# A change to a kernel

A Trainium2 kernel in raw Bass. Each change is traced through the code before it is run; then its result is given, and at the end why.

## The inputs

From the reference program:

~~~python
D_MODEL = 2048
BATCH = 1
SEQ = 256
DEPTH = 2
CHUNK = 64
Q_BLOCK = 128
MLA_HEADS = 8
MLA_Q_RANK = 512
MLA_KV_RANK = 512
MLA_NOPE = 128
MLA_ROPE = 64
MLA_V = 128
ROPE_THETA = 10000.0
GLA_HEADS = 4
GLA_DK = 128
GLA_DV = 256
GLA_GATE_RANK = 16
GLA_GATE_NORM = 16.0
SGU_BLOCK = 128
SGU_DFF = 2 * D_MODEL
SGU_HALF = SGU_DFF // 2
SGU_GROUPS = 16
SGU_GROUP_DIM = SGU_HALF // SGU_GROUPS
N_EXPERTS = 16
N_GROUPS = 4
EXPERTS_PER_GROUP = N_EXPERTS // N_GROUPS
GROUP_SCORE_K = 2
TOP_K = 2
D_EXPERT = 512
ALPHA = (2.0 * DEPTH) ** 0.25
BETA = (8.0 * DEPTH) ** -0.25
EPS = 1e-6
N_EVEN = (DEPTH + 1) // 2
N_ODD = DEPTH // 2
EVEN_WIDTHS = (MLA_Q_RANK, MLA_KV_RANK, MLA_ROPE,
               GLA_HEADS * GLA_DK, GLA_HEADS * GLA_DK, GLA_HEADS * GLA_DV,
               GLA_GATE_RANK, GLA_HEADS * GLA_DV)
EVEN_SPLITS = tuple(int(c) for c in np.cumsum(EVEN_WIDTHS)[:-1])
EVEN_IN = int(sum(EVEN_WIDTHS))
MIX_WIDTH = MLA_HEADS * MLA_V + GLA_HEADS * GLA_DV
~~~

The reference program's inputs, by name, type and shape:

~~~text
x: float32 [1, 256, 2048]
positions: int32 [1, 256]
ev_w_in: float32 [1, 2048, 4176]
ev_q_norm: float32 [1, 512]
ev_kv_norm: float32 [1, 512]
ev_w_uq: float32 [1, 512, 8, 192]
ev_w_ukv: float32 [1, 512, 8, 256]
ev_w_gk2: float32 [1, 16, 512]
ev_b_gk2: float32 [1, 512]
ev_gla_norm: float32 [1, 256]
ev_w_out: float32 [1, 2048, 2048]
od_w_in: float32 [1, 2048, 4096]
od_sgu_ln_g: float32 [1, 2048]
od_sgu_ln_b: float32 [1, 2048]
od_w_s: float32 [1, 16, 128, 128]
od_b_s: float32 [1, 16, 128]
od_w_out: float32 [1, 2048, 2048]
ln_mix_g: float32 [2, 2048]
ln_mix_b: float32 [2, 2048]
ln_ffn_g: float32 [2, 2048]
ln_ffn_b: float32 [2, 2048]
router_w: float32 [2048, 16]
router_b: float32 [16]
moe_w_gate: float32 [2, 16, 2048, 512]
moe_w_up: float32 [2, 16, 2048, 512]
moe_w_down: float32 [2, 16, 512, 2048]
~~~

## The kernel

This version passes the check below. Parts that the changes do not touch are left out, as marked.

~~~python
from contextlib import ExitStack, contextmanager
import numpy as np
import concourse.bass as bass
from concourse import mybir
ALU = mybir.AluOpType
ACT = mybir.ActivationFunctionType
AX_X = mybir.AxisListType.X
F32 = mybir.dt.float32
F32R = mybir.dt.float32r
I32 = mybir.dt.int32
P = 128
D = 2048
SEQ = 256
TT = SEQ // P
KT = D // P
NB = 512
# ... lines 17 to 19 left out
HEADS, NOPE, ROPE, VD = 8, 128, 64, 128
HALF = ROPE // 2
RANK = 512
GH, GDK, GDV, GRANK = 4, 128, 256, 16
# ... lines 24 to 28 left out
CAP = 64
# ... lines 30 to 63 left out
    seen, group, before = [0, 0, 0], [], []
    for sb in range(SB_END):
# ... lines 66 to 79 left out
GROUP, LANDED = ring()
# ... lines 81 to 134 left out
FILLS = (
    [("gqT", t, "a") for t in range(TT)]
    + [("cqT", t, "v") for t in range(TT)] + [("ckvT", t, "v") for t in range(TT)]
    + [("krT", 0, "a")]
    + [("z", t, "v") for t in range(TT)]
    + [("qr", t, "v") for t in range(TT)]
    + [("qn", i, "a") for i in range(4)]
    + [("suf", t, "a") for t in range(TT)] + [("dec", 0, "a")]
    + [("upd", i, "v") for i in range(8)]
    + [("kn", i, "a") for i in range(4)]
    + [("qrT", i, "a") for i in range(4)]
    + [("ob", i, "v") for i in range(4)]
    + [("s", i, "a") for i in range(6)]
    + [("v", i, "a") for i in range(4)]
# ... lines 149 to 154 stand in the diff
EMPTIED = {}
for _who in "av":
    for _k, (_n, _i, _w) in enumerate([f for f in FILLS if f[2] == _who]):
        EMPTIED[(_n, _i)] = (_who, _k + 1)
def build(nc, A, out):
    with ExitStack() as ctx:
        def sem(name):
            return ctx.enter_context(nc.semaphore(name))
        at = [0]
        def sb(name, shape, dt=F32, offset=None):
            size = 4 * int(np.prod(shape[1:]))
            if offset is None:
                offset = at[0]
                at[0] += (size + 31) // 32 * 32
            return nc.alloc_sbuf_tensor_at(name, shape, dt, offset=base + offset)
        base = (nc.sbuf_base + 63) // 64 * 64
        w_land = sb("w_land", [P, 8, 4 * NB])
        w_lo = sb("w_lo", [P, 8, 4 * NB], F32R, offset=0)
        split_at = at[0] // 2
        w_hi = sb("w_hi", [P, 4, 4 * NB], F32R)
        w_all = sb("w_all", [P, 12, 4 * NB], offset=0)
        X = sb("X", [P, TT, D])
        t_at = at[0]
        T_hi = sb("T_hi", [P, KT * SEQ], F32R)
        T_lo = sb("T_lo", [P, KT * SEQ], F32R)
        rows_at = at[0]
        rows = sb("rows", [P, NBLK, 2, NB])
        x0T = sb("x0T", [P, KT, SEQ], offset=rows_at)
        mix_rows = sb("mix_rows", [MIX, NB], offset=rows_at)
# ... lines 184 to 186 left out
        gains = sb("gains", [P, 2, 4])
# ... lines 188 to 202 left out
        H = sb("H", [P, TT, W_IN], offset=b_at)
        r_at = b_at + TT * W_IN * 4
        cosT = sb("cosT", [P, TT, HALF], offset=r_at)
        sinT = sb("sinT", [P, TT, HALF], offset=r_at + 256)
        ropet = sb("ropet", [P, 4, TT, HALF], offset=r_at + 512)
        posi = sb("posi", [P, TT], I32, offset=r_at + 1536)
        posf = sb("posf", [P, TT], offset=r_at + 1568)
        kr_rot = sb("kr_rot", [P, TT, ROPE], offset=r_at + 2624)
        st_at = r_at + 3136
        att = sb("att", [P, 96], offset=st_at)
        tailT = sb("tailT", [TAIL, SEQ], offset=st_at + 384)
        squares = sb("squares", [P, 2, RANK], offset=st_at + 384 + 4 * SEQ)
        o = [split_at]
        def over(name, shape, where=o):
            t = sb(name, shape, offset=where[0])
            where[0] += 4 * int(np.prod(shape[1:]))
            return t
        sc_at = o[0]
        S0 = over("S0", [P, HEADS, P])
        S1 = over("S1", [P, HEADS, SEQ])
        pT0 = over("pT0", [P, HEADS, P])
        pT1 = over("pT1", [P, HEADS, TT, P])
        states = sb("states", [P, GH, 4, GDV], offset=sc_at)
        qrr = over("qrr", [P, TT, HEADS, ROPE])
        o[0] = 2 * split_at
        qnT = over("qnT", [P, HEADS, SEQ])
# ... lines 229 to 245 stand in the diff
        def moe_buf(name, shape, dt=F32):
            t = sb(name, shape, dt, offset=o3[0])
            o3[0] += (4 * int(np.prod(shape[1:])) + 31) // 32 * 32
            return t
        xg = sb("xg", [P, KT, 4 * CAP], offset=rows_at)
# ... lines 251 to 258 left out
        rt = moe_buf("rt", [P, 2, 4, SEQ])
        early = sb("early", [P, 2, 4 * NB], offset=o3[0] - 4 * 2 * 4 * NB)
        place_r = moe_buf("place_r", [P, TT, 4, 2, CAP], F32R)
        placeT = moe_buf("placeT", [P, 2, SEQ], F32R)
# ... lines 263 to 272 left out
        logitsT = moe_buf("logitsT", [P, SEQ])
# ... lines 274 to 277 left out
        o4 = [b_at]
        UV = over("UV", [P, TT, 2 * D], o4)
        U, V = UV[:, :, 0:D], UV[:, :, D:2 * D]
# ... lines 281 to 287 stand in the diff
        inv_var = small[:, 52:54]
        rstd = small[:, 54:56]
        shift = small[:, 56:58]
# ... lines 291 to 304 left out
        att_filled, att_out_a, att_out_v = sem("att_filled"), sem("att_out_a"), sem("att_out_v")
# ... lines 306 to 313 left out
        x_high, x_low = sem("x_high"), sem("x_low")
# ... lines 315 to 320 left out
        mix_in, mix_scaled, mix_high, mix_low, mix_spread, mix_gained = (sem(n) for n in (
            "mix_in", "mix_scaled", "mix_high", "mix_low", "mix_spread", "mix_gained"))
# ... lines 323 to 326 left out
        landed = [[sem(f"landed{g}{j}") for j in range(4)] for g in range(3)]
# ... lines 328 to 333 left out
        silu_done, h_done = sem("silu_done"), sem("h_done")
        cur_ready, weight_ready, slots_filled, slots_out = (sem(n) for n in (
            "cur_ready", "weight_ready", "slots_filled", "slots_out"))
# ... lines 337 to 342 stand in the diff
        over_landed, over_pe, over_act, over_dve = ([sem(f"over{layer}_{n}") for layer in range(DEPTH)]
                                                    for n in ("landed", "pe", "act", "dve"))
        def ge(eng, s, value):
# ... lines 346 to 351 left out
        def only_overflow(eng, name, layer, read):
            many, hint_at = read
            over, rest = f"{name}_over{layer}", f"{name}_rest{layer}"
            eng.br_lt(many, CAP + 1, on_true=rest, on_false=over).branch_hint(hint_at)
            with nc.body(over, valid_engines=[eng.engine]):
# ... lines 357 to 359 left out
        class Chain:
# ... lines 361 to 365 left out
            def wait(self):
                self.eng.wait_ge(self.s, self.n)
# ... lines 368 to 372 left out
        def land(j, n=NB, h=0):
            return w_land[:, 4 * h + j, 0:4 * n].rearrange("p (c n) -> p c n", c=4)
        def hi(j, n=NB):
            return w_hi[:, j, 0:4 * n].rearrange("p (c n) -> p c n", c=4)
        def lo(j, h, n=NB):
            return w_lo[:, 4 * h + j, 0:4 * n].rearrange("p (c n) -> p c n", c=4)
# ... lines 379 to 396 left out
        class Units:
# ... lines 398 to 409 left out
            def slot(self, q, pos):
                return self.ORDER[self.in_ring(q, pos) % 12]
            def landed(self, q, pos):
# ... lines 413 to 433 left out
        def _(sp):
            def load(g, j, src, n=NB, ring=w_land):
                sp.dma_start(ring[:, 4 * g + j, 0:4 * n], src).then_inc(landed[g][j], 16)
# ... lines 437 to 451 left out
            for b in range(2):
                for j in range(4):
                    if b == 0:
                        sp.wait_ge(used, 4 * IN0_FULL + j + 1)
                    else:
                        sp.wait_ge(att_filled, FILL_AT[(("z", 1), ("qr", 1), ("qn", 1), ("qn", 3))[j]] + 1)
                    if b == 0 and j == 0:
                        sp.dma_start(w_land[0:GRANK, 0, 0:NB], A["ev_w_gk2"][0]).then_inc(landed[0][0], 16)
                        sp.dma_start(w_land[GRANK:GRANK + 1, 0, 0:NB], A["ev_b_gk2"]).then_inc(bias_in, 16)
                        continue
                    load(0, j, w_att[4 * b + j - 1])
            for j in range(4):
                sp.wait_ge(att_filled, FILL_AT[(("kn", 1), ("kn", 3), ("v", 1), ("v", 3))[j]] + 1)
# ... lines 465 to 474 left out
            def experts(layer):
                U = Units(layer)
                number = {}
                def body(q, first, last):
# ... lines 479 to 486 left out
                    def fetch(pos, e, part, j):
# ... lines 488 to 500 left out
                        sp.dma_start(w_all[:, s:s + 2, :].rearrange("p u n -> p (u n)"),
                                     moe_src(layer, number[at_e] if layer and at_e >= 4 else at_e, part, j)) \
                            .then_inc(landed[s // 4][s % 4], 16)
# ... lines 504 to 565 left out
        def _(pool):
            def load_rows(g, b, n):
                if n:
                    pool.wait_ge(rows_used, n)
                for i, v in enumerate((g, b)):
# ... lines 571 to 582 left out
            for dst, src in ((rw[:], A["router_w"]),
                             (rbias[:], A["router_b"].rearrange("(o e) -> o e", o=1).partition_broadcast(P)),
                             (gains[:, 0, :], A["ev_q_norm"][0].rearrange("(t p) -> p t", t=4)),
                             (gains[:, 1, :], A["ev_kv_norm"][0].rearrange("(t p) -> p t", t=4)),
                             (gnorm[:], A["ev_gla_norm"].partition_broadcast(P)),
                             (posi[:], pos_v), (gb[:], A["mix_gb"][0])):
                pool.dma_start(dst, src, allow_slow_non_contiguous=True).then_inc(const_in, 16)
            load_mix(0)
            pool.wait_ge(ident_in, 16)
            first_moe()
            pool.wait_ge(logits_done, 1)
            for dst, src in ((rw[:], A["router_w"]), (gb[:], A["mix_gb"][1])):
                pool.dma_start(dst, src).then_inc(const_in, 16)
# ... lines 596 to 602 left out
        def _(pe):
            def three(dst, hi_l, lo_l, hi_r, lo_r, start, stop):
                pe.matmul(dst, hi_l, hi_r, start=start, stop=False)
                pe.matmul(dst, hi_l, lo_r, start=False, stop=False)
                return pe.matmul(dst, lo_l, hi_r, start=False, stop=stop)
# ... lines 608 to 616 left out
            def gemm_unit(sb, pair, j, n=NB, low=None, halfway=None):
                if low is not None:
                    pe.wait_ge(lo_done_v, low)
                else:
                    wait_low(pe, sb, j)
                h = GROUP[sb] if low is None else pair
# ... lines 623 to 636 left out
            def edge_low():
                k = 4 * GROUP[SB_IN1]
                pe.wait_ge(minus_ready, 1)
                pe.wait_ge(landed[GROUP[SB_IN1]][0], 16 * landed_before(SB_IN1, 0) + 16)
# ... lines 641 to 646 left out
            def edge_block(sb, t0, src, ready):
# ... lines 648 to 655 left out
                def half_unit(j, a):
# ... lines 657 to 659 left out
                    w_low, x_low = lo(j, GROUP[sb]), xT_lo[:, 4 * j:4 * j + 4, a * P:(a + 1) * P]
                    x_high = xT_hi[:, 4 * j:4 * j + 4, a * P:(a + 1) * P]
# ... lines 662 to 714 left out
            def begin(name, i=0):
                k = FILL_AT[(name, i)]
                if k >= 8:
                    emptied(*FILLS[k - 8][:2])
                return bank[bank_of(k)]
# ... lines 720 to 722 left out
            def end(ins):
                ins.then_inc(att_filled, 1)
            for a in range(TT):
                b = begin("gqT", a)
                for h in range(GH):
                    ins = pe.transpose(b[:, h * P:(h + 1) * P], H[:, a, GQ + h * GDK:GQ + (h + 1) * GDK], ident)
                end(ins)
            for w, (name, c0) in enumerate((("cqT", CQ), ("ckvT", CKV))):
                for a in range(TT):
                    b = begin(name, a)
# ... lines 733 to 737 left out
                    end(ins)
            b = begin("krT")
            pe.wait_ge(gemm_out_a, IN0_FULL + 1)
            pe.wait_ge(gemm_out_v, IN0_FULL + 1)
            for a in range(TT):
                for r in (slice(0, ROPE), slice(ROPE, P)):
                    ins = pe.matmul(b[r, a * P:(a + 1) * P], kr_rot[:, a, :], ident, start=True, stop=True)
            end(ins)
            pe.wait_ge(landed[0][0], 16 * 6)
            pe.wait_ge(bias_in, 16)
            pe.wait_ge(lr_ready, 1)
            for a in range(TT):
                b = begin("z", a)
                ins = pe.matmul(b[:], lrT[0:GRANK + 1, a * P:(a + 1) * P], w_land[0:GRANK + 1, 0, 0:NB],
# ... lines 752 to 775 stand in the diff
                end(pe.matmul(b[:], cst("suffix"), lg[:, a, :], start=True, stop=True))
            b = begin("dec")
            for a in range(TT):
                for h in range(GH):
                    ins = pe.matmul(b[:, 2 * (TT * h + a):2 * (TT * h + a) + 2], lg[:, a, h * GDK:(h + 1) * GDK],
                                    cst("chunk_of"), start=True, stop=True)
            end(ins)
            pe.wait_ge(kdec_ready, TT)
            for i in range(0, 8, 2):
                banks = [begin("upd", i + cc) for cc in range(2)]
                for k in range(2):
                    for cc in range(2):
                        c, h = state_of(i + cc, k)
                        r = slice(CHUNK * cc, CHUNK * cc + CHUNK)
                        ins = pe.matmul(banks[cc][:, k * GDV:(k + 1) * GDV], kdec[r, c // 2, h * GDK:(h + 1) * GDK],
                                        H[r, c // 2, GV + h * GDV:GV + (h + 1) * GDV], start=True, stop=True)
                        if k:
                            end(ins)
# ... lines 794 to 801 stand in the diff
                pe.wait_ge(qr_rotated, a + 1)
                for k in range(2):
                    h = 4 * q + 2 * k
                    ins = pe.transpose(b[:, k * P:(k + 1) * P], qrr[:, a, h:h + 2, :].rearrange("p h d -> p (h d)"), ident)
                end(ins)
            emptied("upd", 7)
            emptied("gqT", 1)
            for i in range(4):
                a, q = i // 2, i % 2
                b = begin("ob", i)
                for k in range(2):
                    h = 2 * q + k
                    for cc in range(2):
                        s = slice(a * P + cc * CHUNK, a * P + (cc + 1) * CHUNK)
                        ins = pe.matmul(b[cc * CHUNK:(cc + 1) * CHUNK, k * GDV:(k + 1) * GDV], gqT[:, h, s],
                                        states[:, h, 2 * a + cc, :], start=True, stop=True)
                end(ins)
            emptied("kn", 3)
            emptied("qrT", 3)
            for i in range(0, 6, 2):
                a = 0 if i < 2 else 1
                keys = P * (a + 1)
                banks = [begin("s", i + odd) for odd in range(2)]
                for k, h in enumerate(heads_in(i)):
# ... lines 826 to 828 left out
                    for odd, r in enumerate((slice(0, ROPE), slice(ROPE, P))):
                        ins = pe.matmul(banks[odd][:, k * keys:(k + 1) * keys], qrT[r, h // 2, a * P:(a + 1) * P],
                                        krT[r, 0:keys], start=False, stop=True)
# ... lines 832 to 845 stand in the diff
                for k in range(4):
                    if i < 2:
                        src = S0[:, 4 * i + k, :]
# ... lines 849 to 852 left out
                end(ins)
            emptied("pT", 5)
            emptied("v", 3)
            for i in range(4):
                a, q = i // 2, i % 2
                b = begin("o", i)
# ... lines 859 to 864 left out
                end(ins)
# ... lines 866 to 917 left out
            def route_tokens(layer):
# ... lines 919 to 937 left out
                for a in range(TT):
                    dst = bank[0][:, 64 + 32 * a:64 + 32 * a + NEXP]
# ... lines 940 to 946 left out
            def gather(Q, n, qs=range(8), down_rows=None):
                for q in qs:
                    if down_rows is None and q == 2:
                        pe.wait_ge(counts_taken, Q // NQUAD + 1)
                    if down_rows is None:
                        pe.wait_ge(x_low, 8 * (Q // NQUAD) + 2 * (q // 2) + 2)
# ... lines 953 to 956 left out
                    for c in range(2):
                        t = 2 * q + c
                        dst = bank[1 + q % 3][:, c * 4 * CAP:c * 4 * CAP + n * CAP].rearrange("p (e s) -> p e s", e=n)
# ... lines 960 to 979 left out
            def experts(layer):
# ... lines 981 to 983 left out
                def body(q, first, last):
                    Q = NQUAD * layer + q
                    def two_units(pos, dst, cols, start, stop, again=False):
# ... lines 987 to 989 left out
                        else:
                            pe.wait_ge(*U.landed(q, pos))
                        for c in range(4):
                            if in_halves and c == 2:
                                pe.wait_ge(*U.landed(q, pos))
# ... lines 995 to 1030 left out
                    def turn(e):
# ... lines 1032 to 1056 left out
                    def pair_down(k, between=lambda: None):
                        pos = 44 + 2 * k
                        pe.wait_ge(y_lo_done, 8 * Q + 3 + k)
                        pe.wait_ge(*U.landed(q, pos))
# ... lines 1061 to 1075 left out
                    def last_block():
# ... lines 1077 to 1081 left out
                        pe.wait_ge(*U.landed(q, 50))
# ... lines 1083 to 1124 left out
                    def down_wide(pos, e, following):
# ... lines 1126 to 1133 left out
                        pe.wait_ge(*U.landed(q, pos))
# ... lines 1135 to 1139 left out
                        pe.wait_ge(*U.landed(q, pos + 2))
# ... lines 1141 to 1297 left out
        def _(act):
            chain = Chain(act, chain_a)
            def split(sb, n=NB, js=range(4), h=None, count=None):
                for j in js:
# ... lines 1302 to 1305 left out
                    act.wait_ge(landed[h][j], 16 * before + 16)
                    ge(act, used, 4 * sb if count is None and sb == SB_IN1 else 4 * (sb - 1) + j + 1)
                    act.copy(w_hi[:, j, 0:4 * n], w_land[:, 4 * h + j, 0:4 * n]).then_inc(hi_done, 1)
# ... lines 1309 to 1333 left out
            def router_tokens(layer, q):
                for a in range(TT):
                    act.wait_ge(r_filled, 8 * layer + 2 * q + a + 1)
                    act.copy(rt[:, q % 2, :, a * P:(a + 1) * P], bank[4 + a][:].rearrange("p (c s) -> p c s", c=4)) \
                        .then_inc(r_out, 1)
            def out_blocks(layer, sb0):
                split(sb0 + 1)
                for b in range(1, NBLK):
# ... lines 1342 to 1344 left out
                    if b == 1:
                        act.copy(ident_r[:], ident).then_inc(ident_ready, 1)
                        act.copy(fold_r[:], cst("fold")).then_inc(fold_ready, 1)
# ... lines 1348 to 1352 left out
                        act.copy(mix[:, :], mix_rows[:, :]).then_inc(mix_high, 1)
# ... lines 1354 to 1356 left out
            for j in range(4):
                act.wait_ge(xT_in[j], 16)
                act.copy(xT_hi[:, 4 * j:4 * j + 4, :], x0T[:, 4 * j:4 * j + 4, :]).then_inc(t_high, 2)
                split(0, n=TAIL, js=[j])
            def in0_out(b, half):
                act.wait_ge(used, 4 * b + 4)
                act.copy(H[:, 0, bass.ds((b - 1) * NB, NB)], bank[2 * half][:]).then_inc(gemm_out_a, 1)
            split(1)
            act.wait_ge(used, 4)
            act.copy(tailT[:], bank[0][0:TAIL, 0:SEQ]).then_inc(gemm_out_a, 1)
            with act.Fori(0, IN0_FULL // 2 - 1) as i:
# ... lines 1368 to 1373 stand in the diff
                    ge(act, rms_sq, 2 * w + a - 1)
                    act.activation(squares[:, a, :], H[:, a, w * RANK:(w + 1) * RANK], ACT.Square,
                                   accum_out=att[:, 2 * w + a:2 * w + a + 1]).then_inc(rms_sq, 1)
            act.wait_ge(ident_in, 16)
            act.wait_ge(trig_ready, 1)
            act.activation(sinT[:], ropet[:, 0], ACT.Sin).then_inc(trig_done, 1)
            act.activation(cosT[:], ropet[:, 1], ACT.Sin).then_inc(trig_done, 1)
            split(IN0_FULL)
# ... lines 1382 to 1387 stand in the diff
                return bank[bank_of(FILL_AT[(name, i)])]
            def out_(ins):
                ins.then_inc(att_out_a, 1)
            for a in range(TT):
                b = filled("gqT", a)
                out_(act.mul(gqT[:, :, a * P:(a + 1) * P], b[:].rearrange("p (h s) -> p h s", h=GH), GDK ** -0.5))
            act.wait_ge(ones_set, 1)
            act.copy(lrT[0:GRANK, :], tailT[ROPE:TAIL, :]).then_inc(lr_ready, 1)
# ... lines 1396 to 1401 stand in the diff
                chain(act.activation(la[:, a, :], la[:, a, :], ACT.Exp, scale=-1.0))
                chain.wait()
                act.activation(la[:, a, :], la[:, a, :], ACT.Ln, bias=1.0).then_inc(z_soft, 1)
# ... lines 1405 to 1423 stand in the diff
            for i in range(4):
                b = filled("ob", i)
                a, q = i // 2, i % 2
                for k in range(2):
                    m = GH * a + 2 * q + k
# ... lines 1429 to 1431 left out
                if q:
                    act.wait_ge(ob_rec, a + 1)
                    act.activation(att[:, 32 + GH * a:32 + GH * (a + 1)], att[:, 24 + GH * a:24 + GH * (a + 1)],
                                   ACT.Sqrt).then_inc(ob_root, 1)
            for i in range(6):
                b = filled("s", i)
                h0 = heads_in(i)[0]
                if i < 2:
                    dst = S0[:, h0:HEADS:2, :]
                else:
                    dst = S1[:, h0:h0 + 3:2, :]
                out_(act.mul(dst, b[:].rearrange("p (h s) -> p h s", h=dst.shape[1]), (NOPE + ROPE) ** -0.5))
            for a, S in enumerate((S0, S1)):
                act.wait_ge(s_shifted, a + 1)
                act.activation(S[:], S[:], ACT.Exp).then_inc(p_ready, 1)
                for i in (2 * a, 2 * a + 1):
                    b = filled("v", i)
                    half, ta = i // 2, i % 2
                    out_(act.copy(vv[:, ta, half * NB:(half + 1) * NB], b[:]))
            for i in range(6):
                b = filled("pT", i)
                if i < 2:
                    dst = pT0[:, 4 * i:4 * i + 4, :]
                else:
                    dst = pT1[:, 2 * (i - 2):2 * (i - 2) + 2, :, :].rearrange("p h k s -> p (h k) s")
                out_(act.copy(dst, b[:].rearrange("p (h s) -> p h s", h=4)))
# ... lines 1458 to 1474 left out
            def experts(layer):
                U = Units(layer)
                def body(q, first, last):
                    Q = NQUAD * layer + q
                    def up_gate(pos, e):
# ... lines 1480 to 1483 left out
                        act.copy(gu_s[:], bank[0][:]).then_inc(gu_out, 1)
# ... lines 1485 to 1494 left out
                    def slots(e):
# ... lines 1496 to 1498 left out
                        act.copy(placeT[:, e % 2, :], bank[1][:, 0:SEQ]).then_inc(slots_out, 1)
                    def y_out(pos, e, p):
                        act.wait_ge(used, U.used(q, pos + 2 * p + 1))
                        ge(act, scat_fill, 8 * (4 * Q + e) + (0 if is_wide(layer, q, e - 1) else 4 * p - 4))
                        act.copy(y_hi[:, p, :], bank[2 + p][:]).then_inc(y_hi_done, 1)
                    def down_wide(pos, e, following):
                        for p in range(2):
                            act.wait_ge(scat_fill, 8 * (4 * Q + e) + 4 * p)
                            act.wait_ge(used, U.used(q, pos + 2 * p))
                            act.copy(y_hi[0:ALL, 0, :], bank[2][0:ALL, :]).then_inc(wide_hi, 1)
                            act.wait_ge(used, U.used(q, pos + 2 * p + 1))
                            act.copy(y_hi[0:ALL, 1, :], bank[3][0:ALL, :]).then_inc(y_hi_done, 1)
# ... lines 1511 to 1521 left out
                    def slots_pair():
# ... lines 1523 to 1525 left out
                        act.copy(placeT[:, 0, :], bank[1][:, 0:SEQ]).then_inc(slots_out, 2)
# ... lines 1527 to 1550 left out
                    else:
                        silu(3)
                        chain.wait()
# ... lines 1554 to 1556 left out
            def overflow(layer):
                P_, A_ = over_pe[layer], over_act[layer]
                for r in range(1, ROUNDS):
                    with act.Fori(0, NEXP) as e:
# ... lines 1561 to 1568 left out
                        act.copy(placeT[:, 0, :], bank[1][:, 0:SEQ]).then_inc(A_, 1)
                        after(P_, OVER_PE, ("gu", 3))
                        act.copy(gu_s[:], bank[0][:]).then_inc(A_, 1)
# ... lines 1572 to 1574 left out
                        for p in range(2):
                            after(P_, OVER_PE, ("down", p))
                            act.copy(y_hi[:, p, :], bank[2][:]).then_inc(A_, 1)
            def moe(layer):
                sb0 = (SB_MOE0, SB_MOE1)[layer]
                ln = (0, 3)[layer]
                def high(n):
                    for a in range(TT):
                        act.wait_ge(ln_scaled, TT * NBLK * ln + 2 * n + a + 1)
                        act.copy(x_hi[:, a, n * NB:(n + 1) * NB], X[:, a, n * NB:(n + 1) * NB]).then_inc(x_high, 1)
# ... lines 1585 to 1616 left out
            def edge():
                def low(c):
# ... lines 1619 to 1658 left out
            for b in range(2, NBLK):
                split(SB_IN1 + b + 1)
                in1_out(b, b % 2, V, b)
                if b == 2:
                    act.wait_ge(sgu_filled, 5)
                    act.copy(bsT[:], bank[4][:, 0:GROUPS]).then_inc(wsT_copied, 1)
# ... lines 1665 to 1674 left out
        def _(dve):
# ... lines 1676 to 1684 left out
            def transposed(t0, g):
# ... lines 1686 to 1688 left out
                dve.tensor_tensor(xT_lo[v], bank[4 + (g + 2) % 4][:].rearrange("p (c s) -> p c s", c=4), xT_hi[v],
                                  ALU.subtract).then_inc(t_low, 1)
# ... lines 1691 to 1701 left out
            def moments(k, between=lambda: None):
                chain.wait()
                for a in range(TT):
                    chain(dve.bn_aggr(meanvar[:, a, :], stats[:, a].rearrange("p n s -> p (n s)")))
                chain.wait()
                chain(dve.tensor_scalar(inv_var, meanvar[:, :, 1], EPS, None, ALU.add))
                chain.wait()
# ... lines 1709 to 1731 left out
            for j in range(4):
                dve.wait_ge(t_high, 2 * j + 2)
                v = (slice(None), slice(4 * j, 4 * j + 4))
                dve.tensor_tensor(xT_lo[v], x0T[v], xT_hi[v], ALU.subtract).then_inc(t_low, 2)
                split(0, n=TAIL, js=[j])
            def in0_out(b, half):
                dve.wait_ge(used, 4 * b + 4)
                dve.tensor_copy(H[:, 1, bass.ds((b - 1) * NB, NB)], bank[2 * half + 1][:]).then_inc(gemm_out_v, 1)
# ... lines 1740 to 1748 left out
            chain.wait()
            for a in range(TT):
                chain(dve.tensor_scalar(ropet[:, 2, a, :], cst("inv_freq"), posf[:, a:a + 1], None, ALU.mult))
            chain.wait()
            ang, sarg, carg, tmp = (ropet[:, i] for i in (2, 0, 1, 3))
            chain(dve.tensor_scalar(tmp, ang, 1.0 / (2 * np.pi), ROUND, ALU.mult, ALU.add))
            chain.wait()
            chain(dve.tensor_scalar(tmp, tmp, -ROUND, None, ALU.add))
            chain.wait()
            for i, part in enumerate((C2PI_A, C2PI_B, C2PI_C)):
                chain(dve.scalar_tensor_tensor(sarg, tmp, -part, sarg if i else ang, ALU.mult, ALU.add))
                chain.wait()
            def wrap(v):
                for limit, op, back in ((np.pi, ALU.is_gt, -2 * np.pi), (-np.pi, ALU.is_lt, 2 * np.pi)):
                    chain(dve.tensor_scalar(tmp, v, float(limit), float(back), op, ALU.mult))
                    chain.wait()
                    chain(dve.tensor_tensor(v, v, tmp, ALU.add))
                    chain.wait()
            wrap(sarg)
            chain(dve.tensor_scalar(carg, sarg, float(np.pi / 2), None, ALU.add))
            chain.wait()
# ... lines 1770 to 1775 left out
            chain(dve.tensor_scalar(att[:, 4:8], att[:, 0:4], 1.0 / RANK, EPS, ALU.mult, ALU.add))
            chain.wait()
# ... lines 1778 to 1780 left out
            for w in range(2):
                for a in range(TT):
                    v = H[:, a, w * RANK:(w + 1) * RANK]
# ... lines 1784 to 1790 left out
            chain(dve.tensor_tensor(ropet[:, 1], k2, sinT[:], ALU.mult))
            chain(dve.tensor_tensor(ropet[:, 2], k2, cosT[:], ALU.mult))
            chain(dve.tensor_tensor(ropet[:, 3], k1, sinT[:], ALU.mult))
# ... lines 1794 to 1799 stand in the diff
            dve.wait_ge(gemm_out_v, IN0_FULL + 1)
            def filled(name, i=0):
                dve.wait_ge(att_filled, FILL_AT[(name, i)] + 1)
                return bank[bank_of(FILL_AT[(name, i)])]
            def out_(ins):
# ... lines 1805 to 1821 stand in the diff
                cos, sin = heads_of(cosT[:, a, :], HEADS), heads_of(sinT[:, a, :], HEADS)
                chain(dve.tensor_tensor(rtmp[:, 0], q1, cos, ALU.mult))
                chain(dve.tensor_tensor(rtmp[:, 1], q2, sin, ALU.mult))
                chain.wait()
                chain(dve.tensor_tensor(qrr[:, a, :, 0:HALF], rtmp[:, 0], rtmp[:, 1], ALU.subtract))
                chain.wait()
                chain(dve.tensor_tensor(rtmp[:, 0], q2, cos, ALU.mult))
                out_(dve.tensor_tensor(rtmp[:, 1], q1, sin, ALU.mult))
                chain.wait()
                dve.wait_ge(att_out_v, EMPTIED[("qr", a)][1])
                dve.tensor_tensor(qrr[:, a, :, HALF:ROPE], rtmp[:, 0], rtmp[:, 1], ALU.add).then_inc(qr_rotated, 1)
                dve.wait_ge(qr_rotated, a + 1)
            for a in range(TT):
# ... lines 1835 to 1842 stand in the diff
                    upd = b[:, k * GDV:(k + 1) * GDV]
                    if c == 0:
                        ins = dve.tensor_copy(states[:, h, 0, :], upd)
                    else:
                        dve.wait_ge(att_out_v, EMPTIED[("upd", i - (1 if c % 2 else 3))][1])
                        dve.wait_ge(chain_v, chain.n)
# ... lines 1849 to 1854 stand in the diff
                chain(dve.tensor_tensor(v, v, heads_of(gnorm[:], GH), ALU.mult))
            for a in range(TT):
                dve.wait_ge(ob_sq, GH * (a + 1))
                m = att[:, 24 + GH * a:24 + GH * (a + 1)]
                chain(dve.tensor_scalar(m, att[:, 16 + GH * a:16 + GH * (a + 1)], 1.0 / GDV, EPS, ALU.mult, ALU.add))
                chain.wait()
                dve.reciprocal(m, m).then_inc(ob_rec, 1)
                dve.wait_ge(ob_root, a + 1)
                for q in range(2):
                    b = filled("ob", 2 * a + q)
                    for k in range(2):
                        h = 2 * q + k
                        ins = dve.scalar_tensor_tensor(
                            H[:, a, GV + h * GDV:GV + (h + 1) * GDV], b[:, k * GDV:(k + 1) * GDV],
                            att[:, 32 + GH * a + h:33 + GH * a + h], H[:, a, GO + h * GDV:GO + (h + 1) * GDV],
                            ALU.mult, ALU.mult)
                        (out_ if k else chain)(ins)
            for a, S in enumerate((S0, S1)):
# ... lines 1873 to 1875 left out
                chain.wait()
                mx = att[:, 40 + HEADS * a:40 + HEADS * (a + 1)]
                chain(dve.tensor_reduce(mx, S[:], AX_X, ALU.max))
                chain.wait()
                dve.tensor_tensor(S[:], S[:], mx.unsqueeze(2).to_broadcast([P, HEADS, keys]), ALU.subtract) \
                    .then_inc(s_shifted, 1)
            for a, S in enumerate((S0, S1)):
                dve.wait_ge(p_ready, a + 1)
                chain(dve.tensor_reduce(att[:, 56 + HEADS * a:56 + HEADS * (a + 1)], S[:], AX_X, ALU.add))
            chain.wait()
            chain(dve.reciprocal(att[:, 72:88], att[:, 56:72]))
            chain.wait()
# ... lines 1888 to 1896 left out
            def scale_router(layer):
                dve.wait_ge(const_in, 16 * (7 + 2 * layer))
                v = rw[:, :, :].rearrange("p t (k e) -> p t k e", k=2)
                dve.tensor_tensor(v, v, gb[:, :, :].unsqueeze(3).to_broadcast([P, KT, 2, NEXP]), ALU.mult).then_inc(rw_scaled, 1)
                dve.wait_ge(rw_scaled, layer + 1)
                dve.tensor_reduce(rwsum[:], rw[:, :, :].rearrange("p t c -> p c t"), AX_X, ALU.add).then_inc(rw_summed, 1)
            def out_projection(sb0, ev0):
                for b in range(NBLK):
# ... lines 1905 to 1927 left out
                    if b == 1:
                        layer = 0 if sb0 == SB_OUT0 else 1
                        dve.wait_ge(mix_high, layer + 1)
                        dve.tensor_tensor(mix[32:MIX, :], mix_rows[32:MIX, :], mix[32:MIX, :], ALU.subtract).then_inc(mix_low, 1)
# ... lines 1932 to 1935 left out
            def low(layer, n):
                for a in range(TT):
                    v = slice(n * NB, (n + 1) * NB)
                    dve.wait_ge(x_high, 8 * layer + 2 * n + a + 1)
                    dve.tensor_tensor(x_lo[:, a, v], X[:, a, v], x_hi[:, a, v], ALU.subtract).then_inc(x_low, 1)
            def finished(layer, n):
                for i, op in enumerate((ALU.mult, ALU.add)):
                    dve.wait_ge(mix_spread, 2 * NBLK * layer + 2 * n + i + 1)
                    if i:
                        chain.wait()
# ... lines 1946 to 1955 left out
            def route_tokens(layer):
                def step(ins):
                    chain(ins)
                    chain.wait()
# ... lines 1960 to 1971 left out
                    step(dve.tensor_tensor(d, d, cst("before").rearrange("p (i j) -> p i j", i=EPG).unsqueeze(1)
                                           .to_broadcast([P, n, EPG, EPG]), ALU.is_ge))
# ... lines 1974 to 1981 left out
                dve.tensor_copy(logitsT[:, :], bank[7][:, 0:SEQ]).then_inc(logits_out, 1)
                chain.wait()
# ... lines 1984 to 1987 left out
                chain.wait()
# ... lines 1989 to 2001 left out
                dve.tensor_tensor(sel.rearrange("p a (g e) -> p (a g) e", e=EPG), first_two,
                                  order.unsqueeze(2).to_broadcast([P, TT * NGRP, EPG]), ALU.mult).then_inc(sel_ready, 1)
# ... lines 2004 to 2040 left out
            def counts(layer):
                def step(ins):
                    chain(ins)
                    chain.wait()
# ... lines 2045 to 2214 left out
            def overflow(layer):
                P_, A_, V_ = over_pe[layer], over_act[layer], over_dve[layer]
                for r in range(1, ROUNDS):
                    with dve.Fori(0, NEXP) as e:
# ... lines 2219 to 2235 left out
                        for p in range(2):
                            after(A_, OVER_ACT, ("y", p))
                            dve.tensor_tensor(y_lo[:, p, :], bank[2][:], y_hi[:, p, :], ALU.subtract).then_inc(V_, 1)
# ... lines 2239 to 2246 left out
            def moe(layer):
# ... lines 2248 to 2261 left out
                def edge_low(j):
                    s = 4 * GROUP[SB_IN1] + j
                    dve.wait_ge(hi_done, 4 * dense(SB_IN1) + j + 1)
                    dve.tensor_tensor(w_lo[:, s, :], w_land[:, s, :], w_hi[:, j, :], ALU.subtract).then_inc(edge_low_v, 1)
# ... lines 2266 to 2354 left out
~~~

## The check

Each version is built for the chip and then run in the instruction-level simulator with its race detector on. The run must end, and the outputs must be finite and agree with the reference within bounds. A version can fail by a data race, a semaphore race, a deadlock, NaN or inf, wrong values, a read of memory that it has not written, or a refusal by the build. The simulator fills memory that was never written with NaN and refuses most reads of bytes that still belong to an earlier tile.

## Change 1, to the kernel above

~~~diff
--- before.py
+++ after.py
@@ -149,6 +149,8 @@
     + [("pT", i, "a") for i in range(6)]
     + [("o", i, "v") for i in range(4)]
 )
+ATT_UNITS = ((1, 0), (2, 0), (3, 0), (0, 1), (1, 1), (2, 1), (3, 1))
+ATT_DONE = (("qr", 1), ("qn", 1), ("qn", 3), ("kn", 1), ("kn", 3))
 def bank_of(k):
     return (k + 2) % 8
 FILL_AT = {(n, i): k for k, (n, i, _) in enumerate(FILLS)}
@@ -229,17 +231,21 @@
         knT = over("knT", [P, HEADS, SEQ])
         qrT = over("qrT", [P, HEADS // 2, SEQ])
         vv = over("vv", [P, TT, HEADS * VD])
-        assert o[0] <= t_at - 4 * TT * D
+        assert o[0] <= t_at - 4 * TT * D - 16 * SEQ
+        att_hi = sb("att_hi", [P, 2, 4 * NB], F32R, offset=rows_at)
         o2 = [t_at]
-        cqT = over("cqT", [P, 4, SEQ], o2)
-        ckvT = over("ckvT", [P, 4, SEQ], o2)
+        cqT = sb("cqT", [P, 4, SEQ], F32R, offset=o2[0])
+        cqT_lo = sb("cqT_lo", [P, 4, SEQ], F32R, offset=o2[0] + 16 * SEQ)
+        ckvT = sb("ckvT", [P, 4, SEQ], F32R, offset=o2[0] + 32 * SEQ)
+        ckvT_lo = sb("ckvT_lo", [P, 4, SEQ], F32R, offset=t_at - 4 * TT * D - 16 * SEQ)
+        o2[0] += 48 * SEQ
         gqT = over("gqT", [P, GH, SEQ], o2)
         lg = over("lg", [P, TT, GH * GDK], o2)
         kdec = over("kdec", [P, TT, GH * GDK], o2)
         la = over("la", [P, TT, GH * GDK], o2)
         krT = over("krT", [P, SEQ], o2)
         lrT = over("lrT", [32, SEQ], o2)
-        dec = over("dec", [P, GH, 4], o2)
+        dec = sb("dec", [P, GH, 4], offset=st_at + 384 + 4 * SEQ + 8 * RANK)
         rtmp = over("rtmp", [P, 2, HEADS, HALF], o2)
         assert o2[0] <= t_at + 2 * 4 * KT * SEQ
         o3 = [b_at]
@@ -281,7 +287,7 @@
         ws = over("ws", [P, GROUPS, P], o4)
         bs = over("bs", [GROUPS, P], o4)
         bsT = over("bsT", [P, GROUPS], o4)
-        end = max(st_at + 384 + 4 * SEQ + 8 * RANK, o3[0], o4[0])
+        end = max(st_at + 384 + 4 * SEQ + 8 * RANK + 16 * GH, o3[0], o4[0])
         assert base + end <= nc.sbuf_usable_end, (base + end, nc.sbuf_usable_end)
         stats = small[:, 0:TT * 4 * 6].rearrange("p (a n s) -> p a n s", a=TT, n=4)
         meanvar = small[:, 48:52].rearrange("p (a s) -> p a s", a=TT)
@@ -337,6 +343,7 @@
         last_in = [sem(f"last_in{n}") for n in range(NBLK)]
         pair_placed, ffn_rows_in = sem("pair_placed"), sem("ffn_rows_in")
         gate_half_in, block_half_in = sem("gate_half_in"), sem("block_half_in")
+        att_high, att_low = sem("att_high"), sem("att_low")
         wide_hi, wide_lo = sem("wide_hi"), sem("wide_lo")
         column_out, column_hi, column_lo = sem("column_out"), sem("column_hi"), sem("column_lo")
         y_hi_done, y_lo_done, scat_fill, acc_done = (sem(n) for n in ("y_hi_done", "y_lo_done", "scat_fill", "acc_done"))
@@ -752,24 +759,36 @@
                                 start=True, stop=True)
                 end(ins)
             emptied("cqT", 1)
-            pe.wait_ge(landed[0][1], 16 * 6)
+            def parts(n):
+                return [w.rearrange("p (c n) -> p c n", c=4) for w in (att_hi[:, n % 2, :], w_lo[:, ATT_UNITS[n][0], :])]
+            def tokens_by_weights(name, i, n, x_high, x_low):
+                a = i % 2
+                w_high, w_low = parts(n)
+                b = begin(name, i)
+                for c in range(4):
+                    t = slice(a * P, (a + 1) * P)
+                    pe.matmul(b[:], x_high[:, c, t], w_high[:, c, :], start=c == 0, stop=False)
+                    pe.matmul(b[:], x_high[:, c, t], w_low[:, c, :], start=False, stop=False)
+                    ins = pe.matmul(b[:], x_low[:, c, t], w_high[:, c, :], start=False, stop=c == 3)
+                end(ins)
+            pe.wait_ge(att_low, 1)
             for a in range(TT):
-                b = begin("qr", a)
-                for c in range(4):
-                    ins = pe.matmul(b[:], cqT[:, c, a * P:(a + 1) * P], land(1)[:, c, :], start=c == 0, stop=c == 3)
-                end(ins)
-            def per_head(name, i, slot, rhs):
+                tokens_by_weights("qr", a, 0, cqT, cqT_lo)
+            def per_head(name, i, n, x_high, x_low):
+                w_high, w_low = parts(n)
                 b = begin(name, i)
                 for k in range(2):
                     h = (2 * i + k) % 4
+                    m, dst = slice(h * P, (h + 1) * P), b[:, k * SEQ:(k + 1) * SEQ]
                     for c in range(4):
-                        ins = pe.matmul(b[:, k * SEQ:(k + 1) * SEQ], land(slot)[:, c, h * P:(h + 1) * P], rhs[:, c, :],
-                                        start=c == 0, stop=c == 3)
+                        pe.matmul(dst, w_high[:, c, m], x_high[:, c, :], start=c == 0, stop=False)
+                        pe.matmul(dst, w_high[:, c, m], x_low[:, c, :], start=False, stop=False)
+                        ins = pe.matmul(dst, w_low[:, c, m], x_high[:, c, :], start=False, stop=c == 3)
                 end(ins)
             for i in range(4):
                 if i % 2 == 0:
-                    pe.wait_ge(landed[0][2 + i // 2], 16 * 6)
-                per_head("qn", i, 2 + i // 2, cqT)
+                    pe.wait_ge(att_low, 2 + i // 2)
+                per_head("qn", i, 1 + i // 2, cqT, cqT_lo)
             for a in range(TT):
                 b = begin("suf", a)
                 pe.wait_ge(logg_ready, a + 1)
@@ -794,8 +813,8 @@
             emptied("ckvT", 1)
             for i in range(4):
                 if i % 2 == 0:
-                    pe.wait_ge(landed[0][i // 2], 16 * 7)
-                per_head("kn", i, i // 2, ckvT)
+                    pe.wait_ge(att_low, 4 + i // 2)
+                per_head("kn", i, 3 + i // 2, ckvT, ckvT_lo)
             for i in range(4):
                 a, q = i // 2, i % 2
                 b = begin("qrT", i)
@@ -832,14 +851,9 @@
                         if k == NB // keys - 1:
                             end(ins)
             for i in range(4):
-                half, a = i // 2, i % 2
-                if a == 0:
-                    pe.wait_ge(landed[0][2 + half], 16 * 7)
-                b = begin("v", i)
-                for c in range(4):
-                    ins = pe.matmul(b[:], ckvT[:, c, a * P:(a + 1) * P], land(2 + half)[:, c, :],
-                                    start=c == 0, stop=c == 3)
-                end(ins)
+                if i % 2 == 0:
+                    pe.wait_ge(att_low, 6 + i // 2)
+                tokens_by_weights("v", i, 5 + i // 2, ckvT, ckvT_lo)
             for i in range(6):
                 b = begin("pT", i)
                 pe.wait_ge(p_ready, 1 if i < 2 else 2)
@@ -1368,6 +1382,12 @@
                 for p in range(2):
                     split(2 * i + (p + 2), h=p, count=i + 1)
                     in0_out(2 * i + (p + 1), (p + 1) % 2)
+            def att_split(n):
+                slot, turn = ATT_UNITS[n]
+                if n >= 2:
+                    act.wait_ge(att_filled, FILL_AT[ATT_DONE[n - 2]] + 1)
+                act.wait_ge(landed[0][slot], 16 * (6 + turn))
+                act.copy(att_hi[:, n % 2, :], w_land[:, slot, :]).then_inc(att_high, 1)
             act.wait_ge(gemm_out_v, 3)
             for w in range(2):
                 for a in range(TT):
@@ -1382,6 +1402,7 @@
             in0_out(IN0_FULL - 1, 1)
             act.wait_ge(rms_rec, 1)
             act.activation(att[:, 8:12], att[:, 4:8], ACT.Sqrt).then_inc(rms_root, 1)
+            att_split(0)
             in0_out(IN0_FULL, 0)
             def filled(name, i=0):
                 act.wait_ge(att_filled, FILL_AT[(name, i)] + 1)
@@ -1396,6 +1417,7 @@
             b = filled("krT")
             out_(act.copy(krT[:, :], b[:, 0:SEQ]))
             for a in range(TT):
+                att_split(1 + a)
                 b = filled("z", a)
                 chain(act.activation(la[:, a, :], b[:], ACT.Abs))
                 chain.wait()
@@ -1405,19 +1427,25 @@
             for i in range(4):
                 b = filled("qn", i)
                 out_(act.copy(qnT[:, 2 * i:2 * i + 2, :], b[:].rearrange("p (h s) -> p h s", h=2)))
+                if i == 1:
+                    att_split(3)
             for a in range(TT):
                 b = filled("suf", a)
                 out_(act.activation(la[:, a, :], b[:], ACT.Exp))
             b = filled("dec")
             out_(act.activation(dec[:].rearrange("p h c -> p (h c)"), b[:, 0:GH * 4], ACT.Exp))
+            att_split(4)
             for i in range(4):
                 b = filled("kn", i)
                 out_(act.copy(knT[:, 2 * i:2 * i + 2, :], b[:].rearrange("p (h s) -> p h s", h=2)))
+                if i == 1:
+                    att_split(5)
             for i in range(4):
                 b = filled("qrT", i)
                 a, q = i // 2, i % 2
                 out_(act.copy(qrT[:, 2 * q:2 * q + 2, a * P:(a + 1) * P],
                               b[:, 0:2 * P].rearrange("p (h s) -> p h s", h=2)))
+            att_split(6)
             for a in range(TT):
                 v = H[:, a, GO:W_IN]
                 act.activation(v, v, ACT.Silu).then_inc(go_silu, 1)
@@ -1794,6 +1822,12 @@
             chain.wait()
             chain(dve.tensor_tensor(kr_rot[:, :, 0:HALF], ropet[:, 0], ropet[:, 1], ALU.subtract))
             dve.tensor_tensor(kr_rot[:, :, HALF:ROPE], ropet[:, 2], ropet[:, 3], ALU.add).then_inc(kr_rotated, 1)
+            def att_low_part(n):
+                slot = ATT_UNITS[n][0]
+                dve.wait_ge(att_high, n + 1)
+                dve.tensor_tensor(w_lo[:, slot, :], w_land[:, slot, :], att_hi[:, n % 2, :], ALU.subtract) \
+                    .then_inc(att_low, 1)
+            att_low_part(0)
             in0_out(IN0_FULL, 0)
             dve.memset(lrT[:], 1.0).then_inc(ones_set, 1)
             dve.wait_ge(gemm_out_a, IN0_FULL + 1)
@@ -1805,17 +1839,25 @@
                 ins.then_inc(att_out_v, 1)
             def heads_of(x, n):
                 return x.unsqueeze(1).to_broadcast([P, n, x.shape[1]])
-            for w, (name, dst) in enumerate((("cqT", cqT), ("ckvT", ckvT))):
+            for w, (name, high, low) in enumerate((("cqT", cqT, cqT_lo), ("ckvT", ckvT, ckvT_lo))):
                 for a in range(TT):
-                    b = filled(name, a)
-                    out_(dve.tensor_tensor(dst[:, :, a * P:(a + 1) * P], b[:].rearrange("p (c s) -> p c s", c=4),
-                                           gains[:, w, :].unsqueeze(2).to_broadcast([P, 4, P]), ALU.mult))
+                    b, t = filled(name, a), slice(a * P, (a + 1) * P)
+                    chain(dve.tensor_tensor(high[:, :, t], b[:].rearrange("p (c s) -> p c s", c=4),
+                                            gains[:, w, :].unsqueeze(2).to_broadcast([P, 4, P]), ALU.mult))
+                    chain.wait()
+                    for c in range(4):
+                        ins = dve.scalar_tensor_tensor(low[:, c, t], b[:, c * P:(c + 1) * P], gains[:, w, c:c + 1],
+                                                       high[:, c, t], ALU.mult, ALU.subtract)
+                        (out_ if c == 3 else chain)(ins)
+            att_low_part(1)
             for a in range(TT):
                 b = filled("z", a)
                 dve.wait_ge(z_soft, a + 1)
                 out_(dve.scalar_tensor_tensor(lg[:, a, :], b[:], 0.0, la[:, a, :], ALU.min, ALU.subtract))
                 dve.wait_ge(att_out_v, EMPTIED[("z", a)][1])
                 dve.sem_inc(logg_ready, 1)
+                if a == 0:
+                    att_low_part(2)
             for a in range(TT):
                 b = filled("qr", a)[:].rearrange("p (h d) -> p h d", h=HEADS)
                 q1, q2 = b[:, :, 0:HALF], b[:, :, HALF:ROPE]
@@ -1835,8 +1877,11 @@
                 dve.wait_ge(att_out_a, EMPTIED[("suf", a)][1])
                 dve.tensor_tensor(kdec[:, a, :], H[:, a, GK:GK + GH * GDK], la[:, a, :], ALU.mult) \
                     .then_inc(kdec_ready, 1)
+            att_low_part(3)
             dve.wait_ge(att_out_a, EMPTIED[("dec", 0)][1])
             for i in range(8):
+                if i == 4:
+                    att_low_part(4)
                 b = filled("upd", i)
                 for k in range(2):
                     c, h = state_of(i, k)
@@ -1849,6 +1894,8 @@
                         ins = dve.scalar_tensor_tensor(states[:, h, c, :], states[:, h, c - 1, :],
                                                        dec[:, h, c:c + 1], upd, ALU.mult, ALU.add)
                     (out_ if k else chain)(ins)
+            att_low_part(5)
+            att_low_part(6)
             for a in range(TT):
                 dve.wait_ge(go_silu, a + 1)
                 v = H[:, a, GO:W_IN].rearrange("p (h d) -> p h d", h=GH)
~~~

### Trace

1. Hunks in order.
- ATT_UNITS and ATT_DONE: seven (slot, turn) units and five release points.
- SBUF: `att_hi` (two 8 KiB halves) at rows_at; `cqT`, `ckvT` become F32R; `cqT_lo`, `ckvT_lo` added; `dec` moved; `end` grows by 64 bytes in one arm.
- Semaphores `att_high`, `att_low`.
- PE: qr, qn, kn, v become three-product F32R matmuls; waits on `landed[0][..]` become waits on `att_low`.
- ACT: `att_split(n)` at seven places.
- DVE: `att_low_part(n)` at seven places; cqT/ckvT eviction writes a high and a low part.

2. Ring area addresses. `w_land` is 8*2048*4 = 65536 bytes at 0, and `w_lo` is the same bytes. `w_hi` is 65536..98304, X is 98304..114688, so t_at = 114688. From split_at = 32768: S0 4096, S1 8192, pT0 4096, pT1 8192, qrr 4096, ending at 61440, outside slots 0..3. From 65536: qnT to 73728, knT to 81920, qrT to 86016, vv to 94208. The assert bound is 98304-4096 = 94208, met with equality. `ckvT_lo` takes 94208..98304 exactly. These attention buffers do not overlap one another.

3. T area. cqT 0..4096, cqT_lo to 8192, ckvT to 12288 (48*SEQ = 12288), gqT 16384, lg 20480, kdec 24576, la 28672, krT 29696, lrT 30720, rtmp 32768. The limit is 2*4*16*256 = 32768, again equality. `dec` is 4*4*4 = 64 bytes directly after `squares` (2*512*4 = 4096), which matches `8 * RANK`, so it starts where squares ends. The `end` maximum counts it. UV 32768 + ws 8192 + bs 512 + bsT 64 = 41536 past b_at; with W_IN = 4096 (eight full 512-column blocks) dec ends at 41472. The o4 arm already exceeds it, so the total does not grow.

4. Does `ckvT_lo` overwrite w_hi slot 3 while the input GEMM reads it? DVE has passed `in0_out(IN0_FULL, 0)`, which waits `used` 4*8+4 = 36, before the cqT loop. All units are consumed. T_hi and T_lo free at the same point; gqT is written by ACT after its own `in0_out(IN0_FULL, 0)`. At the far end, ckvT_lo is last read by the v fills, which precede o on the PE. vv already occupies w_hi slot 3 until o.

5. Ring reuse. Slot 1 turn 0: `load(0, j, ...)` gives the sixth landing, and `att_split(0)` waits 16*6. ACT copies w_land slot 1 to att_hi half 0; DVE waits `att_high` 1 and subtracts in place into w_lo slot 1; PE waits `att_low` 1. The refill of slot 1 waits `("qr", 1)` filled, after every reader. Slot 2 (n=1) refills after qn 1, slot 3 (n=2) after qn 3. Slot 0 holds gk2 until z 1, then n=3, released by kn 1; n=4 by kn 3, n=5 by v 1, n=6 by v 3. The seventh landing cannot meet a wait for the sixth, because each refill is issued after that slot's split or, for slot 0, after the PE's z. These agree with SP's unchanged lists.

6. att_hi halves. n=2 reuses half 0 and waits qr 1 (n=0 consumed); n=3 waits qn 1; n=4 waits qn 3; n=5 waits kn 1; n=6 waits kn 3. PE waits are 1 for qr, 2 and 3 for qn (n=1,2), 4 and 5 for kn (n=3,4), 6 and 7 for v (n=5,6). All equal n+1, and only DVE increments att_low.

7. Can the new waits form a cycle? Fill numbers: z 7,8; qr 9,10; qn 11..14; suf 15,16; dec 17; upd 18..25; kn 26..29; qrT 30..33.
- First trips: ACT reaches `att_split(0)` after rms_root; it needs slot 1 landed, which needs `used` 34, a PE step independent of block 8's eviction. DVE then evicts block 8.
- `att_split(2)` stands before ACT's z 1 and waits qr 1. qr 0 needs fill 1 emptied, qr 1 needs fill 2; both come earlier. z 1 is not needed.
- qn 2 needs att_low 3: DVE does it after z 0, needing att_high 3 only. Closed.
- Middle: `att_split(3)` needs slot 0's refill, which waits z 1 filled. kn 0 needs att_low 4, done after kdec, before upd is drained. upd 5..7 need suf and dec emptied, which ACT does before split(4).
- kn 2 needs att_low 5, done at i == 4 in the upd loop; ACT's split(4) needs qn 3 filled and slot 1 refilled after qr 1. Closed.
- Last: `att_low_part(6)` needs ACT past qrT 3. Fill 33 needs upd 7 emptied, done by DVE before parts 5 and 6. kn 3 needs upd 3. No cycle.

8. Eviction of cqT. The high part is chained and waited for before the four `scalar_tensor_tensor` reads of it. Only the last increments att_out_v, once per fill, so the EMPTIED counts hold. Do c = 0..2 reach the PE safely? The Trainium skill (VectorE: DVE Perf Modes) says the next operation does not start until the pipe empties, but warns that this is not a data-visibility fence. PE waits on the last operation's increment; ScalarE and VectorE queues are strict FIFO. The upd eviction has the same form with `(out_ if k else chain)(ins)`, which supports the simulator's acceptance but is no chip guarantee.

9. Operand rules. Each low operation has one PSUM input, one SBUF tensor and a [P,1] scalar, within the one-PSUM-input limit. The weight subtraction has two SBUF inputs starting at partition 0. Its in-place output has the same indices as its input, and the two-input form has no 2-port mode. PE operands are F32R on both sides, N is 512 or 256, within one bank. In per_head the second `start` clears the bank's bits only after group k=0 is complete, as the Trainium skill (PSUM — Partial Sum Buffer) requires.

10. Arithmetic. high*high + high*low + low*high is the form of `three`; the low*low term is dropped. In per_head the third product is w_low by x_high, and in tokens_by_weights x_low by w_high, so both cross terms exist. `def low(layer, n)` in DVE is bound after the loop that uses `low` as a variable.

11. att_hi over rows_at. x0T's last readers are the first ACT copies and DVE subtractions, and ACT waited `gemm_out_v` 3 since, which lies after them in DVE order. rows and xg serve later phases. mix_rows is the open case: its NB*4 = 2048 bytes per partition are the head of att_hi half 0, written for n = 0, 2, 4, 6, and out_blocks reads mix_rows at b == 1. Would `load_mix(0)` land before att_split(6)? Its body and wait are left out. A wait only for x0T would give an unordered DMA write against ACT; a wait past attention would be clean. The printed lines show neither.

12. Weighing. Space, counts, buffer turns and the wait graph all close. The riskiest new access is the write of att_hi over rows_at, where mix_rows also lives. The x0T side is closed by `act.wait_ge(gemm_out_v, 3)`, while the mix_rows side depends on an unprinted wait. Should that wait be early, the first failure would be a data race. No printed line shows a fault, so the forecast is a pass with that reservation.

Verdict before the run: it passes the check (chance of passing: 62 in 100).

### Result

The version failed with a data race.

~~~text
RaceCondition: Single-core race (core 0)
WRITE(att_hi_89) without proper synchronization with prior op WRITE(mix_rows_58) that updates mix_in to 16, but this WRITE only waited on mix_in >= 0. The prior op is SDMA packets on SWDGE queue 0 (qPoolDynamic) engines 0,1,2,3,4,5,6,7,8,9,10,11,12,13 (#7 on engine 0).
Prior Instruction I-1775 :  PL DMACopy out=[dt.float32@mix_rows_58_set:[[512, 40], [1, 512]]] in=[dt.float32@in_mix_rows_set:[[512, 40], [1, 512]]] queue=qPoolDynamic mode=Copy oob_is_err=True cce_op=AluOpType.bypass single_packet=False ant_dge_precooked=False  update:S[mix_in]+=16
Current Instruction I-9630 : ACT TensorCopy wait:S[landed01]>=96 out=[dt.float32r@att_hi_89_set:[[4096, 128], [1, 2048]]] in=[dt.float32@w_land_49_set+2048:[[16384, 128], [1, 2048]]]  update:S[att_high]++1
~~~

## Trying a fix

Step 11 found this: the earlier write, I-1775, is `load_mix(0)` raising `mix_in` to 16; the current one, I-9630, is `att_split(0)` into `att_hi` half 0. Waiting on `mix_in` would still destroy `mix_rows`, so the load must follow `("v", 3)`, the last reader.

~~~diff
--- before.py
+++ after.py
@@ -595,4 +595,5 @@
                              (posi[:], pos_v), (gb[:], A["mix_gb"][0])):
                 pool.dma_start(dst, src, allow_slow_non_contiguous=True).then_inc(const_in, 16)
+            pool.wait_ge(att_filled, FILL_AT[("v", 3)] + 1)
             load_mix(0)
             pool.wait_ge(ident_in, 16)
~~~

The v 3 count follows every PE read of `att_hi` and, through `att_low` and `att_high`, every DVE read and ACT write. The row load and all later Pool loads then come after them. No address or count changes. The new risk is a deadlock, should an unprinted line before v 3 need `mix_in` or later Pool work; the printed reader in `out_blocks` comes after attention, so a pass is more likely. Chance of passing: 80 in 100.

The patched version passed the check.

The pass confirms that putting the load after v 3 clears the race without a deadlock; the patched version was not run on a chip. It gives up the early load of `mix_rows`, and `first_moe()` also waits, as it stands behind it on Pool. "the load must follow" is too strong: a separate address for `mix_rows` or `att_hi` would do too, if space allows; the printed lines do not settle whether it does. The bodies of `load_mix` and `first_moe` are left out, so that no line before v 3 needs their loads is borne out by the run alone.

## Why change 1 failed

The deciding rule comes from the message: a write over bytes that an earlier DMA writes must be ordered after that DMA's completion, and ACT had no such order, by a wait of its own or through another engine. The patch takes the other way and issues the DMA only after the last use of the new buffer. A second rule follows from the code: bytes that `act.copy(mix[:, :], mix_rows[:, :])` reads later may not be reused in between.

Before the change no printed attention buffer lay at `rows_at`, so early rows could rest there.

A chip would be harmed: rows landed early are overwritten by weight parts, and rows landing late would corrupt weights in use. The Trainium skill (DMA: Bandwidth & Descriptors) says only the full completion count shows that a DMA's data has landed. Harm on a chip was not run.

The trace in hindsight. Step 11 reached the right pair and even the outcome, "A wait only for x0T would give an unordered DMA write against ACT", then ended in "The printed lines show neither"; step 12 turned that into a pass. It left open that `load_mix(0)` might wait past attention. The printed evidence pointed the other way: the call follows the constant loads and precedes `pool.wait_ge(ident_in, 16)`, the old kernel's printed lines showed no attention use of `rows_at` to wait for, and no hunk touched Pool. Step 11 also missed that ordering the early load before ACT would not help. The patched version puts the missing order on Pool.

Step 8 took the unchanged `(out_ if k else chain)(ins)` form as support for the simulator's acceptance alone and rightly said that it is no chip guarantee. The sums of steps 2 and 3, the waits of steps 5 and 6 and the fill numbers of step 7 recount correctly.

To carry over. When a change lays a new buffer over an offset that a prefetched tensor shares, find that tensor's load on its own queue and its later reader. If the diff does not move a load that stands early, treat the overlap as a fault unless the printed code puts every use of the new buffer either before the load is issued or after the later reader. A wait for the load alone removes the race between the writes but not the loss of the prefetched data.
